# Two transformer layers with windowed and differential attention and convolutional gated feed-forward

A Trainium2 kernel in Tile, and a series of changes to it. Each change is traced through the code, then its result is given.

The kernel keeps the activations transposed, as eight `[128, 512]` tiles of 128 features by 512 tokens, and runs two layers over them. Weights arrive by `nc.sync` DMA in units; `emit_unit` splits each into a high and a low float32r part, and `mm3` builds a product from three matmuls accumulated in a PSUM bank. ScalarE and VectorE carry results out of PSUM, while GpSimd does SBUF arithmetic such as the `pow` in `rsqrt`. `weave` interleaves the generators for attention, the remaining projections and all but the last part of the output projection in trace order. Tiles take slots from pools by tag, and Tile's dependency tracking supplies every semaphore between engines and every wait for a slot.

## The inputs

The reference program's inputs, by name, type and shape:

~~~text
x: float32 [1, 512, 1024]
g_attn: float32 [2, 1024]
w_in: float32 [2, 1024, 2304]
qn_a: float32 [2, 64]
kn_a: float32 [2, 64]
sink: float32 [2, 8]
qn_b: float32 [2, 64]
kn_b: float32 [2, 64]
lq1: float32 [2, 64]
lk1: float32 [2, 64]
lq2: float32 [2, 64]
lk2: float32 [2, 64]
subln: float32 [2, 128]
w_out: float32 [2, 1024, 1024]
g_ffn: float32 [2, 1024]
w_up: float32 [2, 1024, 5632]
conv_w: float32 [2, 3, 2816]
conv_b: float32 [2, 2816]
w_down: float32 [2, 2816, 1024]
~~~

## The kernel

This version passes the check below.

~~~python
import math
from contextlib import ExitStack
import numpy as np
import concourse.bass as bass
import concourse.tile as tile
from concourse import mybir
from concourse._compat import with_exitstack
F32 = mybir.dt.float32
F32R = mybir.dt.float32r
AF = mybir.ActivationFunctionType
ALU = mybir.AluOpType
AX = mybir.AxisListType.X
P = 128
S = 512
D = 1024
NK = D // P
NT = S // P
DEPTH = 2
HD = 64
D_FF = 2816
NF = D_FF // P
EPS = 1e-6
NEG = -1e30
FF_PARTS = ((0, 12), (12, 22))
CHUNKS = ("akv", "aq0", "aq1", "bv0", "bq0", "bk0", "bv1", "bq1", "bk1")
CW = 256
ATT = 92.0
AHEAD = 3
LAG = 2
RP = 4
SMP = 12
EARLY_IN = 4
FIRST_SQ = 4
N_COL = NK + NK + 3 * NF + NF + 1
N_ROW = 4 * HD + 8 + 4 * HD
@with_exitstack
def kernel_body(
    ctx: ExitStack,
    tc: tile.TileContext,
    xT: bass.AP,
    w_in: bass.AP,
    w_out0: bass.AP,
    w_out1: bass.AP,
    w_up: bass.AP,
    w_down: tuple,
    col_par: bass.AP,
    row_par: bass.AP,
    rope: bass.AP,
    mask: bass.AP,
    ident_in: bass.AP,
    out: bass.AP,
    depth: int = DEPTH,
):
    nc = tc.nc
    PSUM = bass.MemoryType.PSUM
    const = ctx.enter_context(tc.tile_pool(name="const", bufs=1))
    sb = ctx.enter_context(tc.tile_pool(name="sb", bufs=1))
    ps = ctx.enter_context(tc.tile_pool(name="ps", bufs=1, space=PSUM))
    def pair(name):
        return sb.tile([P, 2, S], F32R, tag="pair", bufs=8, name=name)
    def keep(name):
        return sb.tile([P, 2, S], F32R, tag="keep", bufs=10, name=name)
    def hid(name, part):
        return sb.tile([P, S], F32R, tag=f"hid{part}", bufs=NK, name=name)
    def prob(name):
        return sb.tile([P, 2, S], F32R, tag="prob", bufs=4, name=name)
    def tmp(name, n=S):
        return sb.tile([P, n], F32, tag="tmp", bufs=8, name=name)
    def rp(name):
        return sb.tile([P, 2, CW], F32, tag="rp", bufs=RP, name=name)
    def small(name, n):
        return sb.tile([P, n], F32, tag="small", bufs=28, name=name)
    def smp(name, n):
        return sb.tile([P, n], F32, tag="smp", bufs=SMP, name=name)
    def mm(name):
        return ps.tile([P, S], F32, tag="mm", bufs=2, name=name)
    def at(name):
        return ps.tile([P, S], F32, tag="at", bufs=2, name=name)
    def sc2(name):
        return ps.tile([P, 2, S], F32, tag="sc", bufs=1, name=name)
    def accum(name):
        return ps.tile([P, S], F32, tag="acc", bufs=1, name=name)
    def tq(name):
        return ps.tile([P, S], F32, tag="tq", bufs=1, name=name)
    cyc = {"i": 0}
    def wide(name):
        cyc["i"] += 1
        i = cyc["i"] % 5
        return sc2(name)[:, 0] if i == 4 else (mm, at)[i % 2](name)
    def turn(name):
        cyc["i"] += 1
        return (mm, at)[cyc["i"] % 2](name)
    def run(gen):
        for _ in gen:
            pass
    def chain(*gens):
        for g in gens:
            yield from g
    def weave(*tracks):
        live = [[g, total, 0.0, None] for g, total in tracks]
        while live:
            free = [v for v in live if v[3] is None or v[3]()]
            tr = min(free, key=lambda v: v[2] / v[1])
            try:
                step = next(tr[0])
                tr[3] = step if callable(step) else None
                if tr[3] is None:
                    tr[2] += step
            except StopIteration:
                live.remove(tr)
    x_sb = [const.tile([P, S], F32, name=f"x{k}") for k in range(NK)]
    x_v = xT.rearrange("(k p) s -> p k s", p=P)
    out_v = out.rearrange("(k p) s -> p k s", p=P)
    ident = const.tile([P, P], F32, name="ident")
    cols = const.tile([P, DEPTH, N_COL], F32, name="cols")
    rope_sb = const.tile([P, 2, NT, HD], F32, name="rope_sb")
    mask_sb = const.tile([P, 3 * P], F32, name="mask_sb")
    ones = const.tile([P, 1], F32, name="ones")
    nhalf = const.tile([P, 1], F32, name="nhalf")
    nc.gpsimd.memset(ones, 1.0)
    nc.gpsimd.memset(nhalf, -0.5)
    c0 = NK
    c1 = c0 + NK
    c2 = c1 + 3 * NF
    c3 = c2 + NF
    units = []
    for l in range(depth):
        for c in range(len(CHUNKS)):
            for u in range(2):
                units.append((w_in[l, c, u], (4, CW), "in" if c < EARLY_IN else "inb"))
        for d in range(4):
            units.append((w_out0[l, d], (8, P), "out"))
        for p in range(2):
            for d in range(2):
                units.append((w_out1[l, p, d], (8, P), "out"))
        for pi, (f0, f1) in enumerate(FF_PARTS):
            for f in range(f0, f1):
                for j in range(2):
                    units.append((w_up[l, f, j], (NK, P), "up"))
            for d in range(NK):
                for u in range(2):
                    units.append((w_down[pi][l, d, u], ((f1 - f0) // 2, P), "down"))
    state = {"emitted": 0, "used": 0}
    ready = []
    def emit_unit():
        i = state["emitted"]
        src, (k, n), kind = units[i]
        raw = sb.tile([P, k, n], F32, tag="wr", bufs=2, name=f"wr{i}")
        hi = sb.tile([P, k, n], F32R, tag="wh", bufs=3, name=f"wh{i}")
        lo = sb.tile([P, k, n], F32R, tag="wl", bufs=3, name=f"wl{i}")
        nc.sync.dma_start(raw, src)
        eng = nc.gpsimd if kind in ("inb", "out") else nc.vector
        for o in ([slice(0, k)] if i > 1 else [slice(j, j + 1) for j in range(k)]):
            nc.scalar.copy(hi[:, o], raw[:, o])
            eng.tensor_tensor(out=lo[:, o], in0=raw[:, o], in1=hi[:, o], op=ALU.subtract)
        ready.append((hi, lo))
        state["emitted"] += 1
    def next_unit():
        while state["emitted"] < min(len(units), state["used"] + 1 + AHEAD):
            emit_unit()
        u = ready[state["used"]]
        state["used"] += 1
        return u
    def mm3(acc, a, b, start, stop):
        nc.tensor.matmul(acc, lhsT=a[0], rhs=b[0], start=start, stop=False)
        nc.tensor.matmul(acc, lhsT=a[0], rhs=b[1], start=False, stop=False)
        nc.tensor.matmul(acc, lhsT=a[1], rhs=b[0], start=False, stop=stop)
    class Norm:
        def __init__(self, l, base, name):
            self.l, self.base, self.name = l, base, name
            self.first = l == 0 and base == 0
            self.x = []
            self.hi = [None] * NK
            self.lo = [None] * NK
            self.part = [sb.tile([P, S], F32, tag="tab", bufs=3, name=f"{name}_sum")]
        def add(self, k, x):
            g = cols[:, self.l, self.base + k:self.base + k + 1]
            self.hi[k] = hid(f"{self.name}_h{k}", 0)
            self.lo[k] = hid(f"{self.name}_l{k}", 1)
            nc.scalar.activation(self.hi[k], x, AF.Copy, scale=g)
            nc.vector.scalar_tensor_tensor(out=self.lo[k], in0=x, scalar=g, in1=self.hi[k],
                                           op0=ALU.mult, op1=ALU.subtract)
            self.x.append(x)
        def square(self, k):
            if self.first and k == FIRST_SQ:
                self.part.append(tmp(f"{self.name}_sum2"))
            sq = self.part[-1] if k == 0 or self.first and k == FIRST_SQ else tmp(f"{self.name}_q{k}")
            if self.first and k < FIRST_SQ:
                nc.gpsimd.tensor_tensor(out=sq, in0=self.x[k], in1=self.x[k], op=ALU.mult)
            else:
                nc.scalar.activation(sq, self.x[k], AF.Square)
            if sq is not self.part[-1]:
                eng = nc.vector if self.first and k >= FIRST_SQ else nc.gpsimd
                eng.tensor_tensor(out=self.part[-1], in0=self.part[-1], in1=sq, op=ALU.add)
        def rms(self):
            acc = accum(f"{self.name}_ss")
            for t in range(NT):
                for k, sq in enumerate(self.part):
                    nc.tensor.matmul(acc[:, t:t + 1], lhsT=sq[:, t * P:(t + 1) * P], rhs=ones,
                                     start=k == 0, stop=k == len(self.part) - 1)
            v = small(f"{self.name}_v", NT)
            nc.vector.tensor_scalar(out=v, in0=acc[:, 0:NT], scalar1=1.0 / D, scalar2=EPS,
                                    op0=ALU.mult, op1=ALU.add)
            r = small(f"{self.name}_r", NT)
            rsqrt(r, v)
            return r
    def rsqrt(o, i):
        e = nhalf if len(i.shape) == 2 else nhalf.unsqueeze(2)
        nc.gpsimd.tensor_tensor(out=o, in0=i, in1=e.broadcast_to(list(i.shape)), op=ALU.pow)
    def split_out(hi, lo, src):
        nc.scalar.copy(hi, src)
        nc.vector.tensor_tensor(out=lo, in0=src, in1=hi, op=ALU.subtract)
    warm = const.tile([P, 1], F32, name="warm")
    nc.scalar.activation(warm, ones, AF.Copy, scale=ones)
    nc.sync.dma_start(cols, col_par)
    nc.sync.dma_start(x_sb[0], x_v[:, 0])
    emit_unit()
    for k in range(1, NK):
        nc.sync.dma_start(x_sb[k], x_v[:, k])
        if k == 4:
            emit_unit()
    nc.sync.dma_start(ident, ident_in)
    nc.sync.dma_start(rope_sb, rope)
    nc.sync.dma_start(mask_sb, mask)
    norm = Norm(0, 0, "na0")
    for k in range(NK):
        norm.add(k, x_sb[k])
    for k in range(NK):
        norm.square(k)
    for l in range(depth):
        lam_init = 0.8 - 0.6 * math.exp(-0.3 * l)
        rows = sb.tile([P, N_ROW], F32, tag="rows", bufs=1, name=f"rows{l}")
        nc.sync.dma_start(rows, row_par[l:l + 1, :].partition_broadcast(P))
        tabs = [None] * 4
        def make_tabs(which):
            for i in which:
                tabs[i] = sb.tile([P, 2, NT, HD], F32, tag="tab", bufs=3, name=f"tab{l}_{i}")
                g = rows[:, i * HD:(i + 1) * HD]
                nc.gpsimd.tensor_tensor(out=tabs[i][:, 0], in0=rope_sb[:, 0],
                                  in1=g.unsqueeze(1).broadcast_to([P, NT, HD]), op=ALU.mult)
                for h in range(2):
                    gs = rows[:, i * HD + 32 * (1 - h):i * HD + 32 * (1 - h) + 32]
                    nc.gpsimd.tensor_tensor(out=tabs[i][:, 1, :, 32 * h:32 * h + 32],
                                      in0=rope_sb[:, 1, :, 32 * h:32 * h + 32],
                                      in1=gs.unsqueeze(1).broadcast_to([P, NT, 32]), op=ALU.mult)
        make_tabs((1, 0))
        if l:
            make_tabs((2, 3))
        sink = rows[:, 256:264]
        nsink = sb.tile([P, 8], F32, tag="nsink", bufs=2, name=f"nsink{l}")
        nc.vector.tensor_scalar(out=nsink, in0=sink, scalar1=-1.0, scalar2=None, op0=ALU.mult)
        lv = rows[:, 264:264 + 256].rearrange("p (a b d) -> p a b d", a=2, b=2)
        lprod = tmp(f"lprod{l}")[:, :2 * HD]
        lp = lprod.rearrange("p (a d) -> p a d", a=2)
        nc.vector.tensor_tensor(out=lp, in0=lv[:, :, 0], in1=lv[:, :, 1], op=ALU.mult)
        ldot = small(f"ldot{l}", 2)
        nc.vector.tensor_reduce(out=ldot, in_=lp, axis=AX, op=ALU.add)
        lexp = small(f"lexp{l}", 2)
        nc.scalar.activation(lexp, ldot, AF.Exp)
        nlam = sb.tile([P, 1], F32, tag="nlam", bufs=2, name=f"nlam{l}")
        nc.vector.tensor_scalar(out=nlam, in0=lexp[:, 1:2], scalar1=lexp[:, 0:1], scalar2=lam_init,
                                op0=ALU.subtract, op1=ALU.subtract)
        r_tok = norm.rms()
        if l == 0:
            make_tabs((2, 3))
        h_in = norm
        def project(name, done, alloc):
            w = [next_unit(), next_unit()]
            for tp in range(NT // 2):
                bank = alloc(f"pj{l}_{name}_{tp}").rearrange("p (t c) -> p t c", t=2)
                for i in range(2):
                    t = 2 * tp + i
                    for k in range(NK):
                        mm3(bank[:, i], (h_in.hi[k][:, t * P:(t + 1) * P], h_in.lo[k][:, t * P:(t + 1) * P]),
                            (w[k // 4][0][:, k % 4, :], w[k // 4][1][:, k % 4, :]), k == 0, k == NK - 1)
                        if k % 4 == 3:
                            if i and k == NK - 1:
                                done(bank, tp)
                            yield 1.3
        def scaled(name, bank, tp):
            raw = rp(name)
            for i in range(2):
                nc.scalar.activation(raw[:, i], bank[:, i], AF.Copy, scale=r_tok[:, 2 * tp + i:2 * tp + i + 1])
            return raw
        def qk_out(raw, tp, tab, dst, nm, rq):
            n = raw.shape[2]
            nh = n // HD
            nm = f"{nm}{l}_{tp}"
            t2 = slice(2 * tp, 2 * tp + 2)
            sq = rp(f"sq_{nm}")[:, :, :n]
            nc.scalar.activation(sq, raw, AF.Square)
            heads = lambda v: v.rearrange("p t (h d) -> p t h d", d=HD)
            ss = smp(f"ss_{nm}", 2 * nh).rearrange("p (t h) -> p t h", t=2)
            nc.vector.tensor_reduce(out=ss, in_=heads(sq), axis=AX, op=ALU.add)
            sv = smp(f"sv_{nm}", 2 * nh).rearrange("p (t h) -> p t h", t=2)
            if rq is None:
                nc.vector.tensor_scalar(out=sv, in0=ss, scalar1=1.0 / HD, scalar2=EPS, op0=ALU.mult, op1=ALU.add)
                rs = smp(f"rs_{nm}", 2 * nh).rearrange("p (t h) -> p t h", t=2)
            else:
                nc.vector.tensor_scalar(out=sv, in0=ss, scalar1=EPS * HD, scalar2=None, op0=ALU.add)
                rs = rq
            rsqrt(rs, sv)
            tb = sq
            for i in range(2):
                sv_ = tab[:, 1, 2 * tp + i].rearrange("p (two d) -> p two d", two=2).unsqueeze(1).broadcast_to([P, nh, 2, 32])
                (nc.vector if nm[1] == "a" else nc.gpsimd).tensor_tensor(
                    out=tb[:, i].rearrange("p (h two d) -> p h two d", two=2, d=32),
                    in0=raw[:, i].rearrange("p (h two d) -> p h two d", two=2, d=32)[:, :, ::-1, :],
                    in1=sv_, op=ALU.mult)
            cv = tab[:, 0, t2].unsqueeze(2).broadcast_to([P, 2, nh, HD])
            nc.gpsimd.tensor_tensor(out=heads(raw), in0=heads(raw), in1=cv, op=ALU.mult)
            nc.gpsimd.tensor_tensor(out=raw, in0=raw, in1=tb, op=ALU.add)
            if rq is None:
                nc.vector.tensor_tensor(out=heads(raw), in0=heads(raw), in1=rs.unsqueeze(3).broadcast_to([P, 2, nh, HD]),
                                        op=ALU.mult)
            nb = n // P
            tr = tq(f"tr_{nm}")[:, :nb * CW].rearrange("p (b q) -> p b q", b=nb)
            for b in range(nb):
                for i in range(2):
                    nc.tensor.transpose(tr[:, b, i * P:(i + 1) * P], raw[:, i, b * P:(b + 1) * P], ident)
            o = slice(tp * CW, (tp + 1) * CW)
            split_out(dst[0][:, :, o], dst[1][:, :, o], tr)
        def v_out(src, hi, lo, t):
            nc.scalar.activation(hi, src, AF.Copy, scale=r_tok[:, t:t + 1])
            nc.vector.scalar_tensor_tensor(out=lo, in0=src, scalar=r_tok[:, t:t + 1], in1=hi,
                                           op0=ALU.mult, op1=ALU.subtract)
        ka_t, va_t = keep(f"ka{l}"), keep(f"va{l}")
        ka = (ka_t[:, 0], ka_t[:, 1])
        va = (va_t[:, 0], va_t[:, 1])
        def akv_done(bank, tp):
            raw = scaled(f"raw_kv{l}_{tp}", bank, tp)
            split_out(*(v[:, tp * CW:(tp + 1) * CW].rearrange("p (t d) -> p t d", t=2) for v in va), raw[:, :, P:])
            qk_out(raw[:, :, :P], tp, tabs[1], [v.unsqueeze(1) for v in ka], "ka", None)
        run(project("akv", akv_done, turn))
        rqa = sb.tile([P, NT, 4, 2], F32, tag="rqa", bufs=1, name=f"rqa{l}")
        rqb = sb.tile([P, NT, 4, 2], F32, tag="rqb", bufs=1, name=f"rqb{l}")
        qa = [(pair(f"qah{l}_{i}"), pair(f"qal{l}_{i}")) for i in range(2)]
        def proj_a(i, alloc):
            yield from project(f"aq{i}", lambda bank, tp: qk_out(
                scaled(f"raw_qa{i}{l}_{tp}", bank, tp), tp, tabs[0], qa[i], f"qa{i}",
                rqa[:, 2 * tp:2 * tp + 2, 2 * i:2 * i + 2, :].rearrange("p t a b -> p t (a b)")), alloc)
        qk = {}
        run(proj_a(0, turn))
        run(proj_a(1, turn))
        y_hi = [None] * 8
        y_lo = [None] * 8
        ya = [(keep(f"yh{l}_{i}"), keep(f"yl{l}_{i}")) for i in range(2)]
        for i in range(4):
            y_hi[i], y_lo[i] = ya[i // 2][0][:, i % 2], ya[i // 2][1][:, i % 2]
        def a_scores(ip, qb):
            kb0, kb1 = max(qb - 1, 0), min(qb + 2, NT)
            n = (kb1 - kb0) * P
            m0 = (kb0 - qb + 1) * P
            nm = f"a{l}_{ip}_{qb}"
            q, k = qa[ip], ka
            mx = small(f"mx_{nm}", 4)
            so = []
            for i in range(2):
                scp = sc2(f"sc_{nm}_{i}")
                sc = (scp[:, 0], scp[:, 1])
                for j, (u, v) in enumerate(((0, 0), (0, 1), (1, 0))):
                    for g in range(2):
                        rs = slice(g * HD, (g + 1) * HD)
                        nc.tensor.matmul(sc[g][:, :n], lhsT=q[u][rs, i, qb * P:(qb + 1) * P],
                                         rhs=k[v][rs, kb0 * P:kb1 * P], start=j == 0, stop=j == 2)
                for g in range(2):
                    s = tmp(f"so_{nm}_{i}_{g}")
                    nc.vector.tensor_tensor_reduce(out=s[:, :n], in0=sc[g][:, :n], in1=mask_sb[:, m0:m0 + n],
                                                   op0=ALU.add, op1=ALU.max, scale=1.0, scalar=-3.0e38,
                                                   accum_out=mx[:, 2 * i + g:2 * i + g + 1])
                    so.append(s)
                yield 1.0
            by_g = lambda v: v.rearrange("p (g i) -> p i g", g=2)[:, 2 * ip:2 * ip + 2, :]
            pairs = lambda v: v.rearrange("p (i g) -> p i g", g=2)
            rq = rqa[:, qb, 2 * ip:2 * ip + 2, :]
            ngm = small(f"ng_{nm}", 4)
            nc.vector.tensor_tensor(out=pairs(mx), in0=pairs(mx), in1=rq, op=ALU.mult)
            nc.vector.scalar_tensor_tensor(out=pairs(ngm), in0=pairs(mx), scalar=-1.0, in1=by_g(nsink),
                                           op0=ALU.mult, op1=ALU.min)
            dn = small(f"dn_{nm}", 4)
            nc.vector.tensor_tensor(out=pairs(dn), in0=pairs(ngm), in1=by_g(sink), op=ALU.add)
            es = small(f"es_{nm}", 4)
            nc.scalar.activation(es, dn, AF.Exp)
            ls = small(f"ls_{nm}", 4)
            for i in range(4):
                nc.scalar.activation(so[i][:, :n], so[i][:, :n], AF.Exp, bias=ngm[:, i:i + 1],
                                     scale=rqa[:, qb, 2 * ip + i // 2, i % 2:i % 2 + 1],
                                     accum_out=ls[:, i:i + 1])
            nc.vector.tensor_tensor(out=ls, in0=ls, in1=es, op=ALU.add)
            rl = small(f"rl_{nm}", 4)
            nc.vector.reciprocal(rl, ls)
            for i in range(4):
                nc.vector.tensor_scalar(out=so[i][:, :n], in0=so[i][:, :n], scalar1=rl[:, i:i + 1], scalar2=None,
                                        op0=ALU.mult)
            a_so[ip, qb] = so
        def a_values(ip, qb):
            kb0, kb1 = max(qb - 1, 0), min(qb + 2, NT)
            nkb = kb1 - kb0
            nm = f"a{l}_{ip}_{qb}"
            so = a_so.pop((ip, qb))
            pv = accum(f"pv_{nm}")
            pb = []
            for b in range(nkb):
                tr = at(f"pt_{nm}_{b}")
                for g in range(2):
                    for i in range(2):
                        o = (2 * g + i) * P
                        nc.tensor.transpose(tr[:, o:o + P], so[2 * i + g][:, b * P:(b + 1) * P], ident)
                pt = prob(f"p_{nm}_{b}")
                split_out(pt[:, 0], pt[:, 1], tr)
                pb.append((pt[:, 0], pt[:, 1]))
                yield 0.5
            for b in range(nkb):
                kb = kb0 + b
                mm3(pv, (va[0][:, kb * P:(kb + 1) * P], va[1][:, kb * P:(kb + 1) * P]), pb[b],
                    b == 0, b == nkb - 1)
                yield 0.65
            for g in range(2):
                rs = slice(g * HD, (g + 1) * HD)
                o = slice(qb * P, (qb + 1) * P)
                split_out(ya[ip][0][rs, :, o], ya[ip][1][rs, :, o],
                          pv[rs, g * 2 * P:(g + 1) * 2 * P].rearrange("p (a q) -> p a q", q=P))
        a_so = {}
        vb = {}
        def bv_done(half, bank, tp):
            v = keep(f"vb{l}_{half}_{tp}")
            vb[half, tp] = (v[:, 0], v[:, 1])
            for i in range(2):
                o = slice(i * CW, (i + 1) * CW)
                v_out(bank[:, i], v[:, 0, o], v[:, 1, o], 2 * tp + i)
        b_st = {}
        def b_scores(half, qb, j):
            h = 2 * half + j
            qp, i = qb // 2, 2 * j + qb % 2
            if i == 0:
                b_st[half, qp] = small(f"bl{l}_{half}_{qp}", 8)
            lsum = b_st[half, qp][:, 2 * i:2 * i + 2]
            nm = f"b{l}_{h}_{qb}"
            mx = small(f"mx_{nm}", 2)
            rq = rqb[:, qb, h, :]
            q, k = qk[half]
            e = []
            scp = sc2(f"sc_{nm}")
            sc = (scp[:, 0], scp[:, 1])
            for i, (u, v) in enumerate(((0, 0), (0, 1), (1, 0))):
                for c in range(2):
                    rs = slice(c * HD, (c + 1) * HD)
                    nc.tensor.matmul(sc[c], lhsT=q[u][rs, j, qb * P:(qb + 1) * P], rhs=k[v][rs, j, :],
                                     start=i == 0, stop=i == 2)
            nc.vector.tensor_reduce(out=mx, in_=scp, axis=AX, op=ALU.max)
            nc.vector.scalar_tensor_tensor(out=mx, in0=mx, scalar=-1.0, in1=rq, op0=ALU.mult, op1=ALU.mult)
            for c in range(2):
                e.append(tmp(f"e_{nm}_{c}"))
                nc.scalar.activation(e[c], sc[c], AF.Exp, bias=mx[:, c:c + 1], scale=rq[:, c:c + 1],
                                     accum_out=lsum[:, c:c + 1])
                yield 0.65
            rl = small(f"rl_{nm}", 1)
            nc.vector.reciprocal(rl, lsum[:, 1:2])
            al = small(f"al_{nm}", 1)
            nc.vector.tensor_scalar(out=al, in0=lsum[:, 0:1], scalar1=rl, scalar2=nlam,
                                    op0=ALU.mult, op1=ALU.mult)
            nc.vector.scalar_tensor_tensor(out=e[0], in0=e[1], scalar=al, in1=e[0], op0=ALU.mult, op1=ALU.add)
            b_st[half, qb, j] = e[0]
        def b_weights(half, qb, j):
            h = 2 * half + j
            w = b_st.pop((half, qb, j))
            if qb % 2 == 0:
                b_st[half, j, "w"] = [prob(f"w{n}_b{l}_{h}_{qb}").rearrange("p a (b q) -> p (a b) q", b=2)
                                      for n in "hl"]
            wt = b_st[half, j, "w"]
            tr = (mm if half and j else at)(f"wt_b{l}_{h}_{qb}")
            for b in range(NT):
                nc.tensor.transpose(tr[:, b * P:(b + 1) * P], w[:, b * P:(b + 1) * P], ident)
            o = slice(qb % 2 * P, qb % 2 * P + P)
            split_out(wt[0][:, :, o], wt[1][:, :, o], tr.rearrange("p (b q) -> p b q", b=NT))
            yield 0.5
        def b_values(half, qp, j):
            if j == 0:
                b_st[half, qp, "acc"] = accum(f"yb{l}_{half}_{qp}")
            yb = b_st[half, qp, "acc"][:, j * CW:(j + 1) * CW]
            wt = b_st.pop((half, j, "w"))
            for b in range(NT):
                vh, vl = (v[:, b % 2 * CW + j * P:b % 2 * CW + j * P + P] for v in vb[half, b // 2])
                mm3(yb, (vh, vl), (wt[0][:, b], wt[1][:, b]), b == 0, b == NT - 1)
                if b % 2:
                    yield 0.7
        def b_norm(half, qp):
            nm = f"yb{l}_{half}_{qp}"
            yb = b_st.pop((half, qp, "acc"))
            y = tmp(f"y_{nm}")
            nc.scalar.activation(y, yb, AF.Copy, scale=cols[:, l, c3:c3 + 1])
            sq = tmp(f"sq_{nm}")
            nc.scalar.activation(sq, yb, AF.Square)
            le = small(f"le_{nm}", 4)
            lsum = b_st.pop((half, qp)).rearrange("p (i c) -> p i c", c=2)[:, :, 0]
            nc.vector.scalar_tensor_tensor(out=le, in0=lsum, scalar=EPS / (1.0 - lam_init) ** 2, in1=lsum,
                                           op0=ALU.mult, op1=ALU.mult)
            yield 0.2
            ss = tq(f"ss_{nm}")
            for i in range(4):
                nc.tensor.matmul(ss[:, i:i + 1], lhsT=sq[:, i * P:(i + 1) * P], rhs=ones, start=True, stop=True)
            rr = small(f"rr_{nm}", 4)
            nc.vector.scalar_tensor_tensor(out=rr, in0=ss[:, :4], scalar=1.0 / (P * (1.0 - lam_init) ** 2), in1=le,
                                           op0=ALU.mult, op1=ALU.add)
            rsqrt(rr, rr)
            yield 0.5
            rt = tq(f"rt_{nm}")
            for i in range(4):
                nc.tensor.matmul(rt[:, i * P:(i + 1) * P], lhsT=rr[:, i:i + 1].broadcast_to([P, P]), rhs=ident,
                                 start=True, stop=True)
            nc.vector.tensor_tensor(out=y, in0=y, in1=rt, op=ALU.mult)
            if qp == 0:
                yh, yl = keep(f"yh{l}_b{half}"), keep(f"yl{l}_b{half}")
                b_st[half, "y"] = (yh, yl)
                for j in range(2):
                    y_hi[4 + 2 * half + j], y_lo[4 + 2 * half + j] = yh[:, j], yl[:, j]
            yh, yl = (v[:, :, qp * CW:(qp + 1) * CW] for v in b_st[half, "y"])
            split_out(yh, yl, y.rearrange("p (j q) -> p j q", j=2))
            b_st["yb", half, qp] = True
            yield 0.5
        def attend():
            seq = [("a", qb, ip) for ip in range(2) for qb in range(NT)]
            seq += [(half, 2 * qp + i, j) for half in range(2) for qp in range(2) for j in range(2) for i in range(2)]
            waiting, norms = [], []
            def values():
                kind, qb, j = waiting.pop(0)
                if kind == "a":
                    yield from a_values(j, qb)
                    if (qb, j) == (NT - 1, 1):
                        b_st["ya"] = True
                    return
                yield from b_weights(kind, qb, j)
                if norms:
                    yield from norms.pop(0)
                if qb % 2:
                    yield from b_values(kind, qb // 2, j)
                    if j:
                        g = b_norm(kind, qb // 2)
                        yield next(g)
                        norms.append(g)
            for kind, qb, j in seq:
                if kind == "a":
                    yield from a_scores(j, qb)
                else:
                    if (qb, j) == (0, 0):
                        yield lambda: ("done", kind) in qk
                    yield from b_scores(kind, qb, j)
                waiting.append((kind, qb, j))
                while len(waiting) > (1 if kind == "a" else LAG):
                    yield from values()
            while waiting:
                yield from values()
            while norms:
                yield from norms.pop(0)
        def proj_b(half):
            qk[half] = ((pair(f"bqh{l}_{half}"), pair(f"bql{l}_{half}")), (pair(f"bkh{l}_{half}"), pair(f"bkl{l}_{half}")))
            yield from project(f"bv{half}", lambda bank, tp: bv_done(half, bank, tp), mm)
            yield from project(f"bq{half}", lambda bank, tp: qk_out(
                scaled(f"raw_bq{half}{l}_{tp}", bank, tp), tp, tabs[2], qk[half][0], f"bq{half}",
                rqb[:, 2 * tp:2 * tp + 2, 2 * half:2 * half + 2, :].rearrange("p t a b -> p t (a b)")), mm)
            yield from project(f"bk{half}", lambda bank, tp: qk_out(
                scaled(f"raw_bk{half}{l}_{tp}", bank, tp), tp, tabs[3], qk[half][1], f"bk{half}", None), mm)
            qk["done", half] = True
        norm = Norm(l, c0, f"nf{l}")
        def out_pass(p, alloc):
            k0, nk = ((0, 4), (4, 2))[p]
            yield lambda: ("ya" if p == 0 else ("yb", 0, 1)) in b_st
            for d in range(NK):
                if d * nk % 8 == 0:
                    w = next_unit()
                acc = alloc(f"wo{l}_{p}_{d}")
                for k in range(nk):
                    kk = d * nk % 8 + k
                    mm3(acc, (w[0][:, kk, :], w[1][:, kk, :]), (y_hi[k0 + k], y_lo[k0 + k]), k == 0, k == nk - 1)
                    if k % 2:
                        yield 1.3
                nc.vector.tensor_tensor(out=x_sb[d], in0=x_sb[d], in1=acc, op=ALU.add)
        def out_last(half, w, alloc):
            yield lambda: ("yb", 1, half) in b_st
            o = slice(half * CW, (half + 1) * CW)
            for d in range(NK):
                acc = alloc(f"wo{l}_2_{half}_{d}")[:, :CW]
                wh, wl = w[d // 4]
                for i, (a, y) in enumerate(((wh, y_hi), (wl, y_hi), (wh, y_lo))):
                    for k in range(2):
                        nc.tensor.matmul(acc, lhsT=a[:, 2 * d % 8 + k, :], rhs=y[6 + k][:, o],
                                         start=i + k == 0, stop=i + k == 3)
                nc.vector.tensor_tensor(out=x_sb[d][:, o], in0=x_sb[d][:, o], in1=acc, op=ALU.add)
                yield 0.65
                if half:
                    norm.add(d, x_sb[d])
                    if d > 1:
                        norm.square(d - 2)
        w_last = []
        def out_tail():
            yield lambda: ("yb", 1, 0) in b_st
            w_last.extend([next_unit(), next_unit()])
            yield from out_last(0, w_last, mm)
        weave((attend(), ATT),
              (chain(proj_b(0), proj_b(1), out_pass(0, mm), out_pass(1, mm), out_tail()), 98.6))
        run(out_last(1, w_last, wide))
        norm.square(NK - 2)
        norm.square(NK - 1)
        r_tok2 = norm.rms()
        rps = accum(f"rps{l}")
        for t in range(NT):
            nc.tensor.matmul(rps[:, t * P:(t + 1) * P], lhsT=r_tok2[:, t:t + 1].broadcast_to([P, P]), rhs=ident,
                             start=True, stop=True)
        rb = tmp(f"rb{l}")
        nc.scalar.copy(rb, rps)
        h = norm
        if l + 1 < depth:
            norm = Norm(l + 1, 0, f"na{l + 1}")
        for pi, (f0, f1) in enumerate(FF_PARTS):
            act = []
            for f in range(f0, f1):
                acc = []
                for j in range(2):
                    w = next_unit()
                    a = wide(f"up{l}_{f}_{j}")
                    for k in range(NK):
                        mm3(a, (w[0][:, k, :], w[1][:, k, :]), (h.hi[k], h.lo[k]), k == 0, k == NK - 1)
                    acc.append(a)
                g = tmp(f"gp{l}_{f}", S + 2)
                nc.gpsimd.memset(g[:, 0:1], 0.0)
                nc.gpsimd.memset(g[:, S + 1:S + 2], 0.0)
                nc.vector.tensor_tensor(out=g[:, 1:S + 1], in0=acc[0], in1=rb, op=ALU.mult)
                cv = tmp(f"cv{l}_{f}")
                cw = [cols[:, l, c1 + j * NF + f:c1 + j * NF + f + 1] for j in range(3)]
                nc.scalar.activation(cv, g[:, 1:S + 1], AF.Identity, scale=cw[1], bias=cols[:, l, c2 + f:c2 + f + 1])
                nc.vector.scalar_tensor_tensor(out=cv, in0=g[:, 0:S], scalar=cw[0], in1=cv, op0=ALU.mult, op1=ALU.add)
                nc.vector.scalar_tensor_tensor(out=cv, in0=g[:, 2:S + 2], scalar=cw[2], in1=cv, op0=ALU.mult, op1=ALU.add)
                nc.scalar.activation(cv, cv, AF.Silu)
                nc.gpsimd.tensor_tensor(out=cv, in0=cv, in1=rb, op=ALU.mult)
                nc.vector.tensor_tensor(out=cv, in0=cv, in1=acc[1], op=ALU.mult)
                a = (pair if f % 2 else keep)(f"act{l}_{f}")
                split_out(a[:, 0], a[:, 1], cv)
                act.append((a[:, 0], a[:, 1]))
            last = pi == len(FF_PARTS) - 1
            for d in range(NK):
                acc = wide(f"dn{l}_{pi}_{d}")
                nk = f1 - f0
                for k in range(nk):
                    if k % (nk // 2) == 0:
                        w = next_unit()
                    kk = k % (nk // 2)
                    mm3(acc, (w[0][:, kk, :], w[1][:, kk, :]), act[k], k == 0, k == nk - 1)
                nc.vector.tensor_tensor(out=x_sb[d], in0=x_sb[d], in1=acc, op=ALU.add)
                if last:
                    if l + 1 < depth:
                        norm.add(d, x_sb[d])
                        if d > 1:
                            norm.square(d - 2)
                        if d == NK - 1:
                            norm.square(d - 1)
                            norm.square(d)
                    else:
                        nc.sync.dma_start(out_v[:, d], x_sb[d])
def _lay_out(inp):
    a = {k: np.asarray(v) for k, v in inp.items()}
    L = DEPTH
    o = {}
    o["xT"] = np.ascontiguousarray(a["x"][0].T)
    heads = [np.arange(h * HD, (h + 1) * HD) for h in range(8)]
    perm_a = np.concatenate([np.concatenate([heads[i], heads[4 + i]]) for i in range(4)])
    qb0, kb0, vb0 = 768, 1280, 1792
    order = np.concatenate([
        np.arange(512, 768), perm_a,
        np.arange(vb0, vb0 + 256), np.arange(qb0, qb0 + 256), np.arange(kb0, kb0 + 256),
        np.arange(vb0 + 256, vb0 + 512), np.arange(qb0 + 256, qb0 + 512), np.arange(kb0 + 256, kb0 + 512)])
    w = a["w_in"][:, :, order].reshape(L, 2, 4, P, len(CHUNKS), CW)
    o["w_in"] = np.ascontiguousarray(w.transpose(0, 4, 1, 3, 2, 5))
    rows = np.concatenate([perm_a, np.arange(512, 1024)])
    w = a["w_out"][:, rows, :].reshape(L, 8, P, NK, P)
    o["w_out0"] = np.ascontiguousarray(
        w[:, :4].reshape(L, 4, P, 4, 2, P).transpose(0, 3, 2, 4, 1, 5).reshape(L, 4, P, 8, P))
    o["w_out1"] = np.ascontiguousarray(
        w[:, 4:].reshape(L, 2, 2, P, 2, 4, P).transpose(0, 1, 4, 3, 5, 2, 6).reshape(L, 2, 2, P, 8, P))
    w = a["w_up"].reshape(L, NK, P, 2, NF, P)
    o["w_up"] = np.ascontiguousarray(w.transpose(0, 4, 3, 2, 1, 5))
    w = a["w_down"].reshape(L, NF, P, NK, P)
    for i, (f0, f1) in enumerate(FF_PARTS):
        o[f"w_down{i}"] = np.ascontiguousarray(
            w[:, f0:f1].reshape(L, 2, (f1 - f0) // 2, P, NK, P).transpose(0, 4, 1, 3, 2, 5))
    col = lambda v: v.reshape(L, -1, P).transpose(2, 0, 1)
    o["col_par"] = np.ascontiguousarray(np.concatenate(
        [col(a["g_attn"]), col(a["g_ffn"]), col(a["conv_w"].reshape(L, -1)), col(a["conv_b"]), col(a["subln"])], axis=2))
    o["row_par"] = np.ascontiguousarray(np.concatenate(
        [a[n] for n in ("qn_a", "kn_a", "qn_b", "kn_b", "sink", "lq1", "lk1", "lq2", "lk2")], axis=1))
    return o
def _shape_constants():
    inv = np.float32(1.0) / (np.float32(10000.0) ** (np.arange(0, HD, 2, dtype=np.float32) / np.float32(HD)))
    ang = np.arange(S, dtype=np.float32)[:, None] * inv[None, :].astype(np.float32)
    c, s = np.cos(ang), np.sin(ang)
    tab = np.stack([np.concatenate([c, c], 1), np.concatenate([-s, s], 1)]).astype(np.float32)
    tab = np.ascontiguousarray(tab.reshape(2, NT, P, HD).transpose(2, 0, 1, 3))
    q = np.arange(P)[:, None]
    k = np.arange(P)[None, :]
    m = np.zeros((P, 3, P), np.float32)
    m[:, 0][k < q] = NEG
    m[:, 2][k > q] = NEG
    return {"rope": tab, "mask": m.reshape(P, 3 * P), "ident": np.eye(P, dtype=np.float32)}
def _build(nc, arrays, depth=DEPTH):
    ap = {n: nc.dram_tensor(n, v.shape, F32, kind="ExternalInput").ap() for n, v in arrays.items()}
    out = nc.dram_tensor("outT", (D, S), F32, kind="ExternalOutput").ap()
    with tile.TileContext(nc, schedule_with_timeline_sim=True) as tc:
        kernel_body(
            tc, ap["xT"], ap["w_in"], ap["w_out0"], ap["w_out1"], ap["w_up"],
            tuple(ap[f"w_down{i}"] for i in range(len(FF_PARTS))), ap["col_par"], ap["row_par"],
            ap["rope"], ap["mask"], ap["ident"], out, depth)
def kernel(**inputs):
    import concourse.bacc as bacc
    from concourse.bass_utils import run_bass_kernel_spmd
    arrays = {**_lay_out(inputs), **_shape_constants()}
    nc = bacc.Bacc("TRN2", target_bir_lowering=False, num_devices=1)
    _build(nc, arrays)
    r = run_bass_kernel_spmd(nc, [arrays], core_ids=[0])
    return np.ascontiguousarray(r.results[0]["outT"].T)[None]
~~~

## The check

Each version is built for the chip and then run in the instruction-level simulator with its race detector on. The run must end, and the outputs must be finite and agree with the reference within bounds. A version can fail by a data race (a PSUM bank conflict among them), a semaphore race, a deadlock, NaN or inf, wrong values, a read of memory that it has not written, or a refusal by the build. The simulator fills memory that was never written with NaN and refuses most reads of bytes that still belong to an earlier tile. Tile gives a tile its slot at its first write; tiles of one tag take their slots in the order in which the code first writes them, while other ready work may be reordered; a deadlock over slots is found when the kernel is built.

## Change 1, to the kernel above

~~~diff
--- before.py
+++ after.py
@@ -271,7 +271,7 @@
                 for i in range(2):
                     t = 2 * tp + i
                     for k in range(NK):
-                        mm3(bank[:, i], (h_in.hi[k][:, t * P:(t + 1) * P], h_in.lo[k][:, t * P:(t + 1) * P]),
+                        mm3(bank[i], (h_in.hi[k][:, t * P:(t + 1) * P], h_in.lo[k][:, t * P:(t + 1) * P]),
                             (w[k // 4][0][:, k % 4, :], w[k // 4][1][:, k % 4, :]), k == 0, k == NK - 1)
                         if k % 4 == 3:
                             if i and k == NK - 1:
@@ -280,7 +280,7 @@
         def scaled(name, bank, tp):
             raw = rp(name)
             for i in range(2):
-                nc.scalar.activation(raw[:, i], bank[:, i], AF.Copy, scale=r_tok[:, 2 * tp + i:2 * tp + i + 1])
+                nc.scalar.activation(raw[:, i], bank[i], AF.Copy, scale=r_tok[:, 2 * tp + i:2 * tp + i + 1])
             return raw
         def qk_out(raw, tp, tab, dst, nm, rq):
             n = raw.shape[2]
~~~

`project` and `scaled` now index the rearranged PSUM view as `bank[i]` where they used `bank[:, i]`. Two things are to be checked: whether `bank[i]` names the 128-partition, `CW`-column block of token tile `t` that `mm3` must write, and whether `bv_done`, which reads `bank[:, i]`, finds there the values that `project` accumulated.

`bank` is a `[128, 512]` PSUM tile rearranged by `"p (t c) -> p t c", t=2` into `[128, 2, 256]`. Its first dimension is the partition. `bank[i]` therefore consumes the partition index and leaves `[2, 256]`, both column halves of one partition, where `bank[:, i]` keeps 128 partitions and takes half `i`. The stationary operand `h_in.hi[k][:, t * P:(t + 1) * P]` has 128 columns, and a matmul computes `lhsT.T @ rhs`, so its output must have 128 partitions. The operand offers a leading dimension of 2. The first matmul in `mm3`, for `akv` with `tp`, `i` and `k` all 0, breaks this rule and the build stops there.

`scaled` carries the same fault: its source `bank[i]` is `[2, 256]` against a `[128, 256]` `raw[:, i]`. It is traced only from `done`, after every `mm3` of that bank, so it is met second.

`bv_done` still reads 128 partitions through `bank[:, i]`, which no write through `bank[i]` would fill. It is called from `proj_b`, which is entered only after `run(project("akv", akv_done, turn))`.

Verdict: the build refuses it.

Result: the version was refused by the build.

~~~text
AssertionError: matmul output partition dimension mismatch: expected 128 (lhsT free dimension), but got 2
  line 334, in kernel_body: run(project("akv", akv_done, turn))
  line 94, in run: for _ in gen:
  line 274, in project: mm3(bank[i], (h_in.hi[k][:, t * P:(t + 1) * P], h_in.lo[k][:, t * P:(t + 1) * P]),
  line 165, in mm3: nc.tensor.matmul(acc, lhsT=a[0], rhs=b[0], start=start, stop=False)
~~~

## Change 2, to the kernel above

~~~diff
--- before.py
+++ after.py
@@ -65,7 +65,7 @@
     def prob(name):
         return sb.tile([P, 2, S], F32R, tag="prob", bufs=4, name=name)
     def tmp(name, n=S):
-        return sb.tile([P, n], F32, tag="tmp", bufs=8, name=name)
+        return sb.tile([P, S + 16], F32, tag="tmp", bufs=8, name=name)[:, :n]
     def rp(name):
         return sb.tile([P, 2, CW], F32, tag="rp", bufs=RP, name=name)
     def small(name, n):
@@ -112,11 +112,11 @@
     x_v = xT.rearrange("(k p) s -> p k s", p=P)
     out_v = out.rearrange("(k p) s -> p k s", p=P)
     ident = const.tile([P, P], F32, name="ident")
-    cols = const.tile([P, DEPTH, N_COL], F32, name="cols")
+    cols = const.tile([P, DEPTH, N_COL + 7], F32, name="cols")
     rope_sb = const.tile([P, 2, NT, HD], F32, name="rope_sb")
     mask_sb = const.tile([P, 3 * P], F32, name="mask_sb")
-    ones = const.tile([P, 1], F32, name="ones")
-    nhalf = const.tile([P, 1], F32, name="nhalf")
+    unit = const.tile([P, 16], F32, name="unit")
+    ones, nhalf, warm = (unit[:, i:i + 1] for i in range(3))
     nc.gpsimd.memset(ones, 1.0)
     nc.gpsimd.memset(nhalf, -0.5)
     c0 = NK
@@ -210,9 +210,8 @@
     def split_out(hi, lo, src):
         nc.scalar.copy(hi, src)
         nc.vector.tensor_tensor(out=lo, in0=src, in1=hi, op=ALU.subtract)
-    warm = const.tile([P, 1], F32, name="warm")
     nc.scalar.activation(warm, ones, AF.Copy, scale=ones)
-    nc.sync.dma_start(cols, col_par)
+    nc.sync.dma_start(cols[:, :, :N_COL], col_par)
     nc.sync.dma_start(x_sb[0], x_v[:, 0])
     emit_unit()
     for k in range(1, NK):
~~~

Each `tmp` tile is allocated `S + 16` wide and sliced to `n`, `cols` gains seven columns per layer, and `ones`, `nhalf` and `warm` become columns of one tile `unit`. Two things are to be checked: whether the enlarged `tmp` slots and `cols` fit in SBUF with everything else, and whether every read of `unit`, `cols` and `tmp` touches only written columns.

In the kernel above, with slots rounded to 32 bytes per partition, `sb` takes 190,368 bytes and `const` 21,440, together 211,808. A `tmp` slot grows from 2,080 to 2,112 bytes, 256 over eight slots. `cols` grows from 864 to 896, and `unit` takes 64 where three one-column tiles took 96. The total is 212,064. The page "SBUF — State Buffer" of the Trainium skill leaves about 208 KiB, 212,992 bytes, so everything fits.

`unit` has columns 0 and 1 written by the two memsets and column 2 by the `warm` activation; `ones` and `nhalf` name columns 0 and 1, and columns 3 to 15 are never read. The DMA fills `cols[:, :, :N_COL]`, 105 columns per layer, and the highest column read is `c3`, 104.

Each `tmp` view has the shape the tile had, and its dim 0 still steps one whole row, now 528 elements. Its users write and read through that view, so the padding is never read. `square` compares `sq` with the same stored view object, so its `is not` test is unaffected.

Verdict: it passes the check.

Result: the version passed the check.

## Change 3, to the kernel above

~~~diff
--- before.py
+++ after.py
@@ -172,7 +172,7 @@
             self.x = []
             self.hi = [None] * NK
             self.lo = [None] * NK
-            self.part = [sb.tile([P, S], F32, tag="tab", bufs=3, name=f"{name}_sum")]
+            self.part = [sb.tile([P, S], F32, tag="sum", bufs=1, name=f"{name}_sum")]
         def add(self, k, x):
             g = cols[:, self.l, self.base + k:self.base + k + 1]
             self.hi[k] = hid(f"{self.name}_h{k}", 0)
@@ -205,8 +205,7 @@
             rsqrt(r, v)
             return r
     def rsqrt(o, i):
-        e = nhalf if len(i.shape) == 2 else nhalf.unsqueeze(2)
-        nc.gpsimd.tensor_tensor(out=o, in0=i, in1=e.broadcast_to(list(i.shape)), op=ALU.pow)
+        nc.gpsimd.tensor_tensor(out=o, in0=i, in1=nhalf.broadcast_to([P, i.shape[1]]), op=ALU.pow)
     def split_out(hi, lo, src):
         nc.scalar.copy(hi, src)
         nc.vector.tensor_tensor(out=lo, in0=src, in1=hi, op=ALU.subtract)
~~~

`Norm`'s first partial sum moves from tag `tab` to its own single-slot tag `sum`, and `rsqrt` broadcasts `nhalf` to `[P, i.shape[1]]` for every input. Two things are to be checked: whether the `nhalf` operand matches the shape of `i` and `o` at every call of `rsqrt`, and whether SBUF has room for the `sum` slot beside the three `tab` slots.

`rsqrt` is called on two kinds of input. `rms` passes `v`, `[P, NT]`, and `b_norm` passes `rr`, `[P, 4]`; there `[P, i.shape[1]]` gives 4 elements against 4. `qk_out` passes `sv`, rearranged by `"p (t h) -> p t h", t=2` to `[P, 2, nh]`. Its `i.shape[1]` is 2, the token tiles alone. For `akv`, `raw[:, :, :P]` has 128 columns, so `nh` is 2: `sv` and `rs` hold 4 elements per partition while the `nhalf` operand holds 2. The first `rms` passes, and then the `rsqrt(rs, sv)` of the first `akv` bank is refused as a `tensor_tensor` with unequal operands.

The `sum` slot is a second fault. The kernel above uses 211,808 bytes per partition across `const` and `sb`. Tag `tab` keeps its three slots, so `sum` adds 512 × 4 = 2,048, giving 213,856. The Trainium skill, "SBUF — State Buffer", leaves about 208 KiB, which is about 1,000 bytes too few. Here the room in SBUF is judged only after the body is traced, so the operand sizes are met first.

Verdict: the build refuses it.

Result: the version was refused by the build.

~~~text
AssertionError: tensor_tensor free size mismatch: AP[0] has 4 elements per partition, AP[2] has 2 elements per partition
  line 277, in project: done(bank, tp)
  line 332, in akv_done: qk_out(raw[:, :, :P], tp, tabs[1], [v.unsqueeze(1) for v in ka], "ka", None)
  line 301, in qk_out: rsqrt(rs, sv)
  line 208, in rsqrt: nc.gpsimd.tensor_tensor(out=o, in0=i, in1=nhalf.broadcast_to([P, i.shape[1]]), op=ALU.pow)
~~~
